# Transformer layer: two feed-forward blocks around mixed differential and masked attention

A Trainium2 kernel in raw Bass, and a series of changes to it. Each change is traced through the code, then its result is given.

The kernel runs one layer over 256 rows of width 2048: a half-weight feed-forward block, four groups of heads in two attention kinds, an output projection and a second feed-forward block. SP streams weight pieces into the four slots of `w_raw`; the scalar engine writes a rounded high part to `w_hi`, the vector engine the remainder to `w_lo`, and the tensor engine sums three products per unit in PSUM. Inside the loop over hidden columns, seven products P1 to P7, some over sums of blocks, replace eight for part of the contraction. Pool applies the q/k norm gains and the partial rotary turn. Counting semaphores order everything: `raw_landed`, `hi_ready`, `lo_ready` and `units_used` carry the weights, `bank_free` the PSUM banks, and `rows_ready`, `rows_turned` and `turn_split` the activations.

## The inputs

The reference program's inputs, by name, type and shape:

~~~text
x: float32 [1, 256, 2048]
ffn1_norm: float32 [1, 2048]
ffn1_w_in: float32 [1, 2048, 11264]
ffn1_w_out: float32 [1, 5632, 2048]
mix_norm: float32 [1, 2048]
w_in: float32 [1, 2048, 6144]
a_q_norm: float32 [1, 128]
a_k_norm: float32 [1, 128]
b_q_norm: float32 [1, 64]
b_k_norm: float32 [1, 64]
lambda_q1: float32 [1, 64]
lambda_k1: float32 [1, 64]
lambda_q2: float32 [1, 64]
lambda_k2: float32 [1, 64]
a_out_norm: float32 [1, 128]
b_out_norm: float32 [1, 128]
w_out: float32 [1, 2048, 2048]
ffn2_norm: float32 [1, 2048]
ffn2_w_in: float32 [1, 2048, 11264]
ffn2_w_out: float32 [1, 5632, 2048]
~~~

## The kernel

This version passes the check below. Parts that the changes do not touch are left out, as marked.

~~~python
from contextlib import ExitStack
import numpy as np
import concourse.bass as bass
from concourse import mybir
ALU = mybir.AluOpType
ACT = mybir.ActivationFunctionType
F32 = mybir.dt.float32
F32R = mybir.dt.float32r
I32 = mybir.dt.int32
AX_X = mybir.AxisListType.X
P = 128
SEQ = 256
TT = SEQ // P
D = 2048
FF = 5632
HD = 128
SUB = 64
NC = 512
KT = 4
KD = D // P
KF = FF // P
EPS = 1e-6
ROPE_THETA = 500000.0
PATTERNS = ((128, 1), (512, 4), (2048, 16))
SCALE_A = HD ** -0.5
SCALE_B = SUB ** -0.5
LAMBDA_INIT = 0.8 - 0.6 * float(np.exp(-0.3 * 0))
MASKED = -1e30
ROOT_MAGIC = 0x5F3759DF
RAW = 4
RING = 4
UK = 2
PARTS_D = [KT] * (KD // KT)
PARTS_F = [KT] * 8 + [3] * 4
assert sum(PARTS_F) == KF and len(PARTS_F) % RAW == 0
UNITS_D, UNITS_F = 2 * len(PARTS_D), 2 * len(PARTS_F)
FFN_ITERS = FF // NC
HEADS_C = NC // HD
GROUP_AT = (2, 3, 0, 1)
GROUPS = len(GROUP_AT)
IN_UNITS = 20
IN_LOOPS = FFN_ITERS - 1
IN_FIRST = 16
IN_PIECES = ((0, 0), (0, 1), (0, 2), (0, 3), (1, 3), (1, 0), (1, 1), (1, 2))
IN_FREED = (2, 4, 6, 11, 14, 16, 18, 20)
IN_RAW = ((0, 0, 2), (0, 2, 2), (1, 0, 2), (1, 2, 2), (2, 0, 2), (2, 2, 2),
# ... lines 47 to 49 left out
SUM_OF = {P5: 1, P7: 2, P6: 3, P4: 4}
assert len(IN_RAW) == IN_UNITS and IN_UNITS % RING == 0
B_GROUPS = 2
HEADS = GROUPS * HEADS_C
B_HEADS = B_GROUPS * HEADS_C
SEG = 3 * len(PARTS_D)
N_IN, N_OUT, N_QKV, N_PROJ = FFN_ITERS * 8, 4 * len(PARTS_F), GROUPS * SEG, 4 * len(PARTS_D)
PROJ_ORDER = [(c, j) for j in range(3) for c in (0, 1)] + [(2, 0), (2, 1), (2, 2), (0, 3), (1, 3), (2, 3)] + [(3, j) for j in range(4)]
PROJ_BANK = (0, 1, 2, 1)
PIECE = np.cumsum([0, N_IN, N_OUT, N_QKV, N_PROJ, N_IN, N_OUT]).tolist()
UNITS_IN = IN_FIRST + IN_LOOPS * IN_UNITS
UNIT = np.cumsum([0, UNITS_IN, 2 * N_OUT, 2 * N_QKV, 2 * N_PROJ, UNITS_IN, 2 * N_OUT]).tolist()
READS = np.cumsum([[0, 0, 0], [FFN_ITERS, 0, 0], [2, 2, 0], [6, 6, 0], [1, 2, 1], [FFN_ITERS, 0, 0], [2, 2, 0]], axis=0).tolist()
IN1, OUT1, QKV, PROJ, IN2, OUT2 = range(6)
ROWS = np.cumsum([0, 4, FFN_ITERS, 4, 4, 4, FFN_ITERS]).tolist()
R_NORM1, R_FFN1, R_NORMX, R_MIX, R_NORM2, R_FFN2 = range(6)
TAIL = (0, 1, 1, 1, 1, 1, 2, 1, 1, 1, 1, 1, 1, 1, 2)
assert len(TAIL) == SEG + 3 and sum(TAIL) <= 2 * PROJ_ORDER.index((0, 3))
assert sum(TAIL[:SEG - 1]) <= 2 * PROJ_ORDER.index((2, 0))
XG_TURN = {21: 0, 24: 1, 27: 2}
XG_UPDATE = {23: 0, 25: 1, 27: 2, 35: 3}
XG_SQUARE = {24: 0, 26: 1, 29: 2}
# ... lines 72 to 83 left out
N_ROPE = 2 * TT * 16 + 2 * TT * 8
N_CONST = P + TT * SEQ + N_ROPE
def hybrid_layer_kernel(nc, x, ffn1_norm, ffn1_w_in, ffn1_w_out, mix_norm, w_in, a_q_norm, a_k_norm, b_q_norm,
# ... lines 87 to 90 left out
    def tiled(w):
        return w[0].rearrange("(c p) n -> p c n", p=P)
    with ExitStack() as ctx:
        def sb(name, shape, dt=F32, stack=ctx):
            return stack.enter_context(nc.sbuf_tensor(name, shape, dt))
        def sem(name):
            return ctx.enter_context(nc.semaphore(name))
# ... lines 98 to 105 left out
        h_lo = sb("h_lo", [P, KD, SEQ], F32R)
        w_raw = sb("w_raw", [P, RAW, KT, NC])
        w_hi = sb("w_hi", [P, RING, UK, NC], F32R)
        w_lo = sb("w_lo", [P, RING, UK, NC], F32R)
        gains = sb("gains", [P, 4 * HD + 2 * SUB])
        dump = sb("dump", [P, NC], mybir.dt.bfloat16)
        sumsq = sb("sumsq", [P, TT, 4])
        rstd = sb("rstd", [P, TT])
        lam = sb("lam", [P, 4])
        root = sb("root", [P, 104])
        with ExitStack() as hidden:
            act_hi = sb("act_hi", [P, KF, SEQ], F32R, hidden)
            act_lo = sb("act_lo", [P, KF, SEQ], F32R, hidden)
        with ExitStack() as attention:
            mix_hi = sb("mix_hi", [P, KD, SEQ], F32R, attention)
            mix_lo = sb("mix_lo", [P, KD, SEQ], F32R, attention)
            qkv = sb("qkv", [P, 2, 3, TT, NC], F32, attention)
            squares = sb("squares", [P, TT, NC], F32, attention)
            rot = sb("rot", [P, 4, P], F32, attention)
            masked = sb("masked", [P, TT, SEQ], F32, attention)
            mask = sb("mask", [P, TT, SEQ], F32, attention)
            probs = sb("probs", [P, 2, TT, SEQ], F32, attention)
            weights = sb("weights", [P, TT, SEQ], F32, attention)
            qk_t = sb("qk_t", [P, 2, SEQ], F32, attention)
            w_t = sb("w_t", [P, TT, SEQ], F32, attention)
            head_sq = sb("head_sq", [P, TT, HD], F32, attention)
            head_ss = sb("head_ss", [P, TT * HEADS_C], F32, attention)
            head_rstd = sb("head_rstd", [P, TT * HEADS_C], F32, attention)
            lam_in = sb("lam_in", [P, 4, SUB], F32, attention)
            lam_prod = sb("lam_prod", [P, 2, SUB], F32, attention)
            qk_ss = sb("qk_ss", [P, TT * 8], F32, attention)
            qk_rstd = sb("qk_rstd", [P, TT * 8], F32, attention)
            row_max = sb("row_max", [P, 4], F32, attention)
            neg_max = sb("neg_max", [P, 4], F32, attention)
            row_sum = sb("row_sum", [P, 4], F32, attention)
            row_inv = sb("row_inv", [P, 2, 4], F32, attention)
            neg_lam_inv = sb("neg_lam_inv", [P, 2], F32, attention)
        acc = [ctx.enter_context(nc.psum_tensor(f"acc{i}", [P, TT, NC], F32)) for i in range(2)]
        turn = [ctx.enter_context(nc.psum_tensor(f"turn{i}", [P, TT * NC], F32)) for i in range(2)]
# ... lines 145 to 184 left out
        partial_added = sem("partial_added")
        up_ready = sem("up_ready")
        gated = sem("gated")
        lam_sums = sem("lam_sums")
        lam_exps = sem("lam_exps")
        qk_squared = sem("qk_squared")
        qk_summed = sem("qk_summed")
        qk_scaled = sem("qk_scaled")
        qk_normed = sem("qk_normed")
        qk_turned = sem("qk_turned")
        qk_t_ready = sem("qk_t_ready")
        scored = sem("scored")
        max_ready = sem("max_ready")
        probs_ready = sem("probs_ready")
        weights_ready = sem("weights_ready")
        w_turned = sem("w_turned")
        w_t_ready = sem("w_t_ready")
        head_done = sem("head_done")
        head_moved = sem("head_moved")
        head_copied = sem("head_copied")
        stored = sem("stored")
        def place(stage, q):
            if stage == PROJ:
                return PROJ_BANK[q], PROJ_BANK[:q].count(PROJ_BANK[q])
            return q % 2, q // 2
        def wait_read(eng, stage, q):
            b, before = place(stage, q)
            eng.wait_ge(bank_free[b], READS[stage][b] + before + 1)
        def turned_at(s):
            u, phase = divmod(s, 3)
            return phase == 2 and (u == HEADS or u % HEADS_C == 1 and u > 1)
        def unit_k(parts, v):
            k0, count = sum(parts[:v // 2]), parts[v // 2]
            return (k0 + UK, count - UK) if v % 2 else (k0, UK)
        def tail():
            return [(SEG * (GROUPS - 1) + i, sum(TAIL[:i]), count) for i, count in enumerate(TAIL)]
# ... lines 221 to 223 left out
        def _(sp):
            def load(src, col, k0, count, slot, freed=None):
                if freed is not None:
                    sp.wait_ge(lo_ready, freed)
                sp.dma_start(w_raw[:, slot % RAW, 0:count, :],
                             src[:, k0:k0 + count, bass.ds(col, NC)]).then_inc(raw_landed[slot % RAW], 16)
            def load_chunk(src, col, parts, stage, p0, first=0):
                for j in range(first, len(parts)):
                    load(src, col, sum(parts[:j]), parts[j], j, 2 * (p0 + j - RAW + 1) + UNIT[stage])
            def load_first(src, s_in, first=0):
                for n in range(first, 2 * len(PARTS_D)):
                    load(src, n // len(PARTS_D) * FF, n % len(PARTS_D) * KT, KT, n, UNIT[s_in] + 2 * (n - RAW + 1))
            def load_in(src, s_in, i):
                base = UNIT[s_in] + IN_FIRST
                for n, (half, piece) in enumerate(IN_PIECES):
                    if n >= RAW:
                        freed = i * IN_UNITS + (base + IN_FREED[n - RAW])
                    else:
                        freed = i * IN_UNITS + (base - IN_UNITS + IN_FREED[n + RAW])
                    load(src, i * NC + (NC + half * FF), piece * KT, KT, n, freed)
            def ffn(w1, w2, s_in, s_out, gain):
                gate_up = tiled(w1)
                if s_in == IN2:
                    load_first(gate_up, s_in)
                with sp.Fori(0, IN_LOOPS) as i:
                    load_in(gate_up, s_in, i)
                down = tiled(w2)
                for j in range(RAW):
                    load(down, 0, sum(PARTS_F[:j]), PARTS_F[j], j, UNIT[s_out] - IN_UNITS + IN_FREED[j + RAW])
                if gain is not None:
                    sp.wait_ge(units_used, UNIT[s_out] - IN_UNITS + P7 + 1)
                    sp.dma_start(gain_row[:, :], gain.to_broadcast([P, D])).then_inc(gain_landed, 16)
                load_chunk(down, 0, PARTS_F, s_out, 0, RAW)
                with sp.Fori(1, 4) as n:
                    load_chunk(down, n * NC, PARTS_F, s_out, n * len(PARTS_F))
            gate_up1 = tiled(ffn1_w_in)
            for c in range(4):
                cols = slice(c * NC, (c + 1) * NC)
                sp.dma_start(x_sb[:, :, cols], x_dram[:, :, cols]).then_inc(x_landed[c], 16)
                sp.dma_start(gain_row[:, cols], ffn1_norm[:, cols].to_broadcast([P, NC])).then_inc(x_landed[c], 16)
                if c:
                    load(gate_up1, 0, KT * (c - 1), KT, c - 1)
            load(gate_up1, 0, KT * 3, KT, 3)
            sp.dma_start(cst[:, P:P + N_ROPE], consts[:, P + TT * SEQ:N_CONST]).then_inc(const_landed, 16)
            for gain, dst in ((a_q_norm, g_aq), (a_k_norm, g_ak), (a_out_norm, g_ao), (b_out_norm, g_bo),
                              (b_q_norm, g_bq), (b_k_norm, g_bk)):
                sp.dma_start(dst, gain.to_broadcast([P, gain.shape[1]])).then_inc(const_landed, 16)
            for n, vec in enumerate((lambda_q1, lambda_k1, lambda_q2, lambda_k2)):
                sp.dma_start(lam_in[:, n, :], vec.to_broadcast([P, SUB])).then_inc(const_landed, 16)
            load_first(gate_up1, IN1, RAW)
            ffn(ffn1_w_in, ffn1_w_out, IN1, OUT1, mix_norm)
            qkv_w = tiled(w_in)
            for g in range(GROUPS):
                base = (GROUP_AT[g] // 2) * 3 * (D // 2) + (GROUP_AT[g] % 2) * NC
                for kind in range(3):
                    load_chunk(qkv_w, base + kind * (D // 2), PARTS_D, QKV, SEG * g + 4 * kind)
                if g == 0:
                    sp.wait_ge(units_used, UNIT[QKV])
                    sp.dma_start(mask[:, :, :], consts[:, P:P + TT * SEQ]
                                 .rearrange("p (t s) -> p t s", t=TT)).then_inc(mask_landed, 16)
            sp.wait_ge(rows_ready, ROWS[R_MIX])
            sp.dma_start(gain_row[:, :], ffn2_norm.to_broadcast([P, D])).then_inc(gain_landed, 16)
            proj_w = tiled(w_out)
            for n, (c, j) in enumerate(PROJ_ORDER):
                load(proj_w, c * NC, GROUP_AT[j] * KT, KT, n, 2 * (n - RAW + 1) + UNIT[PROJ])
            ffn(ffn2_w_in, ffn2_w_out, IN2, OUT2, None)
            for c in range(4):
                wait_read(sp, OUT2, c)
                sp.dma_start(out_dram[:, :, c * NC:(c + 1) * NC],
                             x_sb[:, :, c * NC:(c + 1) * NC]).then_inc(stored, 16)
            sp.wait_ge(stored, 64)
        @block.tensor
        def _(pe):
            def unit(u, slot, k0, count, lhs, bank, first, last):
                pe.wait_ge(lo_ready, u + 1)
                for kk in range(count):
                    for t in range(TT):
# ... lines 301 to 304 left out
                        mm = nc.tensor.matmul(o, lo, w_hi[:, slot, kk, :], start=False,
                                              stop=last and kk == count - 1)
                mm.then_inc(units_used, 1)
            def chunk(parts, u0, vs, lhs, bank, split=None):
                for v in vs:
                    if split is not None and v % 2 == 0:
                        pe.wait_ge(turn_split, split + v // 2 + 1)
                    k0, count = unit_k(parts, v)
                    unit(u0 + v, v % RING, k0, count, lhs, bank, v == 0, v == 2 * len(parts) - 1)
            def bank_wait(stage, b, uses):
                if not isinstance(uses, int) or READS[stage][b] + uses:
                    pe.wait_ge(bank_free[b], uses + READS[stage][b])
            def turn_rows(r, buf, split, pair=None):
                pair = buf if pair is None else pair
                pe.wait_ge(rows_ready, r + 1)
                if split is not None:
                    pe.wait_ge(turn_split, split)
                for k in range(4):
                    for t in range(TT):
                        mm = nc.tensor.transpose(turn4[pair][:, k, t * P:(t + 1) * P],
                                                 rows[:, buf, t, k * P:(k + 1) * P], ident)
                mm.then_inc(rows_turned, 1)
            h, act = (h_hi, h_lo), (act_hi, act_lo)
            def in_unit(u0, v, k0, count, bank, start, stop):
                unit(u0 + v, v % RING, k0, count, h, bank, start, stop)
            def form(u0, v, lhs, o, start, stop):
                pe.wait_ge(lo_ready, u0 + v + 1)
                hi, lo = lhs
                for kk in range(UK):
                    nc.tensor.matmul(o, hi[:, kk, :], w_hi[:, v % RING, kk, :], start=start and kk == 0, stop=False)
                    nc.tensor.matmul(o, hi[:, kk, :], w_lo[:, v % RING, kk, :], start=False, stop=False)
                    mm = nc.tensor.matmul(o, lo[:, kk, :], w_hi[:, v % RING, kk, :], start=False,
                                          stop=stop and kk == UK - 1)
                mm.then_inc(units_used, 1)
            def block_of(k0, t):
                return tuple(a[:, k0:k0 + UK, t * P:(t + 1) * P] for a in h)
            def sum_of(n):
                return s_hi[:, n - 1], s_lo[:, n - 1]
            def hidden_first(s_in, r0):
                u0 = UNIT[s_in]
                bank_wait(s_in, 0, 0)
                if s_in == IN1:
                    chunk(PARTS_D, u0, range(1), h, 0, r0 - 4)
                    turn_rows(r0 - 2, xg_at[2], r0 - 3)
                    chunk(PARTS_D, u0, range(1, 4), h, 0, r0 - 4)
                else:
                    chunk(PARTS_D, u0, range(4), h, 0, r0 - 4)
                turn_rows(r0 - 1, 0, r0 - 1)
                chunk(PARTS_D, u0, range(4, 8), h, 0, r0 - 4)
                bank_wait(s_in, 1, 0)
                chunk(PARTS_D, u0 + 8, range(8), h, 1)
            def hidden(s_in, i, r0, n):
                u0 = i * IN_UNITS + (UNIT[s_in] + IN_FIRST)
                copies = i * 3 + 3 * IN_LOOPS * n
                bank_wait(s_in, 0, i + 1)
                for v in range(4):
                    in_unit(u0, v, 2 * v, UK, 0, v == 0, False)
                pe.wait_ge(s_ready, n + 1)
                turn_rows(i + r0, 0, i + r0)
                for v in range(4, 6):
                    in_unit(u0, v, 2 * v, UK, 0, False, False)
                if s_in == IN2:
                    pe.wait_ge(bank_free[2], READS[s_in][2])
                form(u0, P1, block_of(KD - 4, 0), partial[0], True, True)
                form(u0, P5, sum_of(1), partial[1], True, True)
                form(u0, P2, block_of(KD - 2, 0), banks[0][:, 0, :], False, True)
                pe.wait_ge(partial_copied, copies + 1)
                form(u0, P6, sum_of(2), partial[0], True, True)
                form(u0, P4, block_of(KD - 2, 1), banks[0][:, 1, :], False, True)
                form(u0, P3, sum_of(4), banks[1][:, 0, :], True, False)
                pe.wait_ge(partial_copied, copies + 2)
                form(u0, P7, sum_of(3), partial[0], True, True)
                for v in range(P7 + 1, IN_UNITS):
                    k0 = 2 * (v - P7 - 1) if v < IN_UNITS - 1 else KD - 5
                    count = IN_RAW[v][2]
                    pe.wait_ge(lo_ready, u0 + v + 1)
                    for kk in range(count):
                        for t in range(TT):
                            hi, lo = (a[:, k0 + kk, t * P:(t + 1) * P] for a in h)
                            o = banks[1][:, t, :]
                            begun = t == 0 or v > P7 + 1 or kk > 0
                            nc.tensor.matmul(o, hi, w_hi[:, v % RING, kk, :], start=not begun, stop=False)
                            nc.tensor.matmul(o, hi, w_lo[:, v % RING, kk, :], start=False, stop=False)
                            mm = nc.tensor.matmul(o, lo, w_hi[:, v % RING, kk, :], start=False,
                                                  stop=v == IN_UNITS - 1 and kk == count - 1)
                    mm.then_inc(units_used, 1)
            def down(s_out, i, r0, turns):
                for b in range(2):
                    u0 = i * (2 * UNITS_F) + UNIT[s_out] + b * UNITS_F
                    bank_wait(s_out, b, i)
                    chunk(PARTS_F, u0, range(4), act, b)
                    if b < turns:
                        r = i * 2 + (r0 + FFN_ITERS - 1 + b)
                        turn_rows(r, b, r - b)
                    chunk(PARTS_F, u0, range(4, 20), act, b)
                    pe.wait_ge(turn_split, r0 + FFN_ITERS)
                    chunk(PARTS_F, u0, range(20, UNITS_F), act, b)
            def ffn(s_in, s_out, r0, n, final):
                hidden_first(s_in, r0)
                with pe.Fori(0, IN_LOOPS) as i:
                    hidden(s_in, i, r0, n)
                if final:
                    down(s_out, 0, r0, 1)
                    down(s_out, 1, r0, 0)
                else:
                    with pe.Fori(0, 2) as i:
                        down(s_out, i, r0, 2)
            def turn_qk(u):
                g, n = divmod(u, HEADS_C)
                pe.wait_ge(qk_normed, 2 * g + 2)
                if u >= 2:
                    pe.wait_ge(head_copied, u - 1)
                for a in range(2):
                    for t in range(TT):
# ... lines 419 to 421 left out
            def scores(u):
                pe.wait_ge(qk_t_ready, u + 1)
                if u:
                    pe.wait_ge(probs_ready, u)
                subs = 2 if u < B_HEADS else 1
                width = HD // subs
# ... lines 428 to 433 left out
            def turn_weights(u):
                pe.wait_ge(weights_ready, u + 1)
                src = weights if u < B_HEADS else probs[:, 0]
                for kt in range(TT):
# ... lines 438 to 492 left out
            for g in range(GROUPS):
                for j in range(SEG):
                    q = 3 * g + j // 4
                    if j % 4 == 0:
                        bank_wait(QKV, q % 2, q // 2)
                    chunk(PARTS_D, UNIT[QKV] + 8 * q, range(2 * (j % 4), 2 * (j % 4) + 2), h, q % 2,
                          ROWS[R_NORMX] if q == 0 else None)
# ... lines 500 to 514 left out
        def _(act):
            def split_hi(stage, first, last, parts):
                for v in range(first, last):
                    u = UNIT[stage] + v
                    count = unit_k(parts, v % (2 * len(parts)))[1]
                    act.wait_ge(raw_landed[v // 2 % RAW], (PIECE[stage] // RAW + v // 2 // RAW + 1) * 16)
                    if u >= RING:
                        act.wait_ge(units_used, u - RING + 1)
                    k0 = v % 2 * UK
                    nc.scalar.activation(w_hi[:, v % RING, 0:count, :], w_raw[:, v // 2 % RAW, k0:k0 + count, :],
                                         ACT.Copy).then_inc(hi_ready, 1)
            def split_in_hi(s_in, i, n, first, last):
                for v in range(first, last):
                    later, w = divmod(v, IN_UNITS)
                    piece, k0, count = IN_RAW[w]
                    if w in SUM_OF:
                        act.wait_ge(sum_ready, i * 4 + (4 * IN_LOOPS * n + SUM_OF[w]))
                    else:
                        act.wait_ge(raw_landed[piece % RAW],
                                    i * 32 + (PIECE[s_in] // RAW + 2 * later + piece // RAW + 3) * 16)
                    act.wait_ge(units_used, i * IN_UNITS + (UNIT[s_in] + IN_FIRST + v - RING + 1))
                    nc.scalar.activation(w_hi[:, v % RING, 0:count, :], w_raw[:, piece % RAW, k0:k0 + count, :],
                                         ACT.Copy).then_inc(hi_ready, 1)
            def turn_split_hi(r, dst, k, pair):
                act.wait_ge(rows_turned, r + 1)
                nc.scalar.activation(dst[:, bass.ds(k, 4), :], turn4[pair], ACT.Copy).then_inc(turn_hi, 1)
            def square_x(n, c):
                for t in range(TT):
                    before = 2 * (4 * n + c) + t
                    if before:
                        act.wait_ge(x_squared, before)
                    nc.scalar.activation(dump[:, :], x_sb[:, t, c * NC:(c + 1) * NC],
                                         ACT.Square, accum_out=sumsq[:, t, c:c + 1]).then_inc(x_squared, 1)
            def copy_partial(s_in, i):
                act.wait_ge(units_used, i * IN_UNITS + (UNIT[s_in] + IN_FIRST + P1 + 1))
                nc.scalar.activation(rows[:, 0, 0, :], partial[0], ACT.Copy).then_inc(partial_copied, 1)
            def silu(s_in, i):
                act.wait_ge(bank_free[0], i + (READS[s_in][0] + 2))
                for t in range(TT):
                    s = nc.scalar.activation(rows[:, 0, t, :], rows[:, 0, t, :], ACT.Silu, scale=rstd[:, t:t + 1])
                s.then_inc(gated, 1)
            def hidden(s_in, i, n):
                split_in_hi(s_in, i, n, 8, 10)
                copy_partial(s_in, i)
                split_in_hi(s_in, i, n, 10, 18)
                silu(s_in, i)
                split_in_hi(s_in, i, n, 18, 24)
            def ffn(s_in, s_out, r0, n, updated, final):
                split_hi(s_in, 4, 6, PARTS_D)
                updated()
                square_x(2 * n, 3)
                split_hi(s_in, 6, 8, PARTS_D)
                turn_split_hi(r0 - 1, h_hi, 12, 0)
                split_hi(s_in, 8, 9, PARTS_D)
                act.wait_ge(turn_split, r0)
                nc.scalar.activation(rows[:, 1, 0, :].rearrange("p (k s) -> p k s", s=SEQ), turn4[0][:, 0:UK, :],
                                     ACT.Copy).then_inc(half_copied, 1)
                split_hi(s_in, 9, 10, PARTS_D)
                act.wait_ge(s_raw_ready, n + 1)
                nc.scalar.activation(s_hi[:, :, :, :].rearrange("p f k s -> p (f k s)"),
                                     rows[:, 0, :, :].rearrange("p t n -> p (t n)"), ACT.Copy).then_inc(s_hi_ready, 1)
                split_hi(s_in, 10, 12, PARTS_D)
                act.wait_ge(s_ready, n + 1)
                act.wait_ge(rstd_ready, 2 * n + 1)
                act.wait_ge(units_used, UNIT[s_in] + UNITS_D)
                for t in range(TT):
                    s = nc.scalar.activation(rows[:, 0, t, :], acc[0][:, t, :], ACT.Silu, scale=rstd[:, t:t + 1])
                s.then_inc(bank_free[0], 1)
                split_hi(s_in, 12, 20, PARTS_D)
                with act.Fori(0, IN_LOOPS) as i:
                    split_in_hi(s_in, i, n, 4, 8)
                    turn_split_hi(i + r0, act_hi, i * 4, 0)
                    hidden(s_in, i, n)
                for c in range(4):
                    first = c * UNITS_F
                    split_hi(s_out, first + 4, first + 6, PARTS_F)
                    if c and not final:
                        wait_read(act, s_out, c - 1)
                        square_x(2 * n + 1, c - 1)
                    split_hi(s_out, first + 6, first + 8, PARTS_F)
                    r = r0 + FFN_ITERS - 1 + c
                    if c == 0:
                        turn_split_hi(r, act_hi, KF - 4, 0)
                    elif not final:
                        turn_split_hi(r, h_hi, 4 * (c - 1), xg_at[c - 1])
                    last = first + UNITS_F if final and c == 3 else first + UNITS_F + 4
                    split_hi(s_out, first + 8, last, PARTS_F)
            def copy_chunk(q):
                g, kind = divmod(q, 3)
                act.wait_ge(units_used, UNIT[QKV] + UNITS_D * (q + 1))
                if g >= 2:
                    if kind < 2:
# ... lines 607 to 609 left out
                for t in range(TT):
                    s = nc.scalar.activation(qkv[:, g % 2, kind, t, :], acc[q % 2][:, t, :], ACT.Copy,
                                             scale=rstd[:, t:t + 1])
                s.then_inc(bank_free[q % 2], 1)
                if kind < 2:
                    m = 2 * g + kind
                    if m:
                        act.wait_ge(qk_summed, m)
                    wait_read(act, QKV, q)
                    nc.scalar.activation(squares[:, :, :], qkv[:, g % 2, kind, :, :], ACT.Square).then_inc(qk_squared, 1)
            def copy_qk_t(u):
                act.wait_ge(qk_turned, u + 1)
                if u:
                    act.wait_ge(scored, u)
                nc.scalar.activation(qk_t[:, :, :], qk_turn, ACT.Copy).then_inc(qk_t_ready, 1)
            def exps(u):
                act.wait_ge(max_ready, u + 1)
                if u:
                    act.wait_ge(w_turned, u)
                    act.wait_ge(weights_ready, u)
                subs = 2 if u < B_HEADS else 1
                for c in range(subs):
                    for t in range(TT):
                        i = TT * c + t
                        src = masked[:, t, :] if subs == 1 else score[:, c, t, :]
                        s = nc.scalar.activation(probs[:, c, t, :], src, ACT.Exp, bias=neg_max[:, i:i + 1],
                                                 scale=SCALE_A if subs == 1 else SCALE_B,
                                                 accum_out=row_sum[:, i:i + 1])
                s.then_inc(probs_ready, 1)
            def copy_w_t(u):
                act.wait_ge(w_turned, u + 1)
                if u:
                    act.wait_ge(head_done, u)
                nc.scalar.activation(w_t[:, :, :], w_turn, ACT.Copy).then_inc(w_t_ready, 1)
            def copy_head(u):
                g, n = divmod(u, HEADS_C)
                act.wait_ge(head_done, u + 1)
                if n == 0:
                    act.wait_ge(rows_turned, ROWS[R_MIX] + max(g - 1, 0))
                    act.wait_ge(rows_ready, ROWS[R_MIX] + g)
                if u:
                    act.wait_ge(head_copied, u)
# ... lines 652 to 723 left out
        def _(dve):
            chain = [0]
            def link(ins):
                chain[0] += 1
                ins.then_inc(dve_chain, 1)
                dve.wait_ge(dve_chain, chain[0])
# ... lines 730 to 737 left out
            def split_in_lo(s_in, i, first, last):
                for v in range(first, last):
                    piece, k0, count = IN_RAW[v % IN_UNITS]
                    dve.wait_ge(hi_ready, i * IN_UNITS + (UNIT[s_in] + IN_FIRST + v + 1))
                    nc.vector.tensor_tensor(w_lo[:, v % RING, 0:count, :], w_raw[:, piece % RAW, k0:k0 + count, :],
                                            w_hi[:, v % RING, 0:count, :].bitcast(F32),
                                            ALU.subtract).then_inc(lo_ready, 1)
            def weight_sum(o, a, b, op):
                nc.vector.tensor_tensor(o, a, b, op).then_inc(sum_ready, 1)
            def turn_split_lo(r, dst_hi, dst_lo, k, pair):
                dve.wait_ge(turn_hi, r + 1)
                nc.vector.tensor_tensor(dst_lo[:, bass.ds(k, 4), :], turn4[pair],
                                        dst_hi[:, bass.ds(k, 4), :].bitcast(F32),
                                        ALU.subtract).then_inc(turn_split, 1)
# ... lines 752 to 766 left out
            def norm_factor(n):
                dve.wait_ge(x_squared, 8 * (n + 1))
                link(nc.vector.tensor_reduce(rstd[:, :], sumsq[:, :, :], AX_X, ALU.add))
                inverse_root(rstd[:, :], rstd[:, :], D, rstd_ready, n + 1)
            def gain_x(r, c, turned):
                if turned:
                    dve.wait_ge(rows_turned, turned)
                cols = slice(c * NC, (c + 1) * NC)
                nc.vector.tensor_tensor(rows[:, xg_at[c], :, :], x_sb[:, :, cols],
                                        gain_row[:, cols].unsqueeze(1).to_broadcast([P, TT, NC]),
                                        ALU.mult).then_inc(rows_ready, 1)
            def add(o, psum, other):
                return nc.vector.tensor_tensor(o, psum, other, ALU.add)
            def hidden(s_in, i, n, r):
                u0 = UNIT[s_in] + IN_FIRST
                g_0, g_1 = (w_raw[:, 3, k:k + UK, :] for k in (0, UK))
                u_0, u_1 = (w_raw[:, 0, k:k + UK, :] for k in (0, UK))
                sums = i * 4 + 4 * IN_LOOPS * n
                copies = i * 3 + 3 * IN_LOOPS * n
                done = i + (IN_LOOPS * n + 1)
                split_in_lo(s_in, i, 4, 7)
                dve.wait_ge(raw_landed[0], i * 32 + (PIECE[s_in] // RAW + 4) * 16)
                weight_sum(g_0, u_0, g_0, ALU.subtract)
                weight_sum(u_0, u_1, u_0, ALU.subtract)
                turn_split_lo(r, act_hi, act_lo, i * 4, 0)
                split_in_lo(s_in, i, 7, 8)
                weight_sum(g_0, u_1, g_0, ALU.subtract)
                split_in_lo(s_in, i, 8, 9)
                dve.wait_ge(sum_ready, sums + 3)
                weight_sum(g_1, g_1, g_0, ALU.subtract)
                split_in_lo(s_in, i, 9, 13)
                dve.wait_ge(units_used, i * IN_UNITS + (u0 + P6 + 1))
                dve.wait_ge(partial_copied, copies + 1)
                add(rows[:, 1, 0, :], partial[0], rows[:, 0, 0, :]).then_inc(partial_copied, 1)
                split_in_lo(s_in, i, 13, 16)
                dve.wait_ge(units_used, i * IN_UNITS + (u0 + P7 + 1))
                dve.wait_ge(partial_copied, copies + 2)
                add(rows[:, 0, 1, :], partial[0], rows[:, 1, 0, :]).then_inc(partial_copied, 1)
                add(rows[:, 1, 0, :], partial[1], rows[:, 1, 0, :])
                split_in_lo(s_in, i, 16, 17)
                dve.wait_ge(partial_copied, copies + 3)
                add(rows[:, 1, 1, :], partial[1], rows[:, 0, 1, :]).then_inc(partial_added, 1)
                dve.wait_ge(partial_added, done)
                add(rows[:, 0, :, :], acc[0][:, :, :], rows[:, 0, :, :]).then_inc(bank_free[0], 1)
                split_in_lo(s_in, i, 17, 24)
                dve.wait_ge(units_used, i * IN_UNITS + (u0 + IN_UNITS))
                add(rows[:, 1, :, :], acc[1][:, :, :], rows[:, 1, :, :]).then_inc(up_ready, 1)
                dve.wait_ge(up_ready, done)
                dve.wait_ge(gated, done)
                for t in range(TT):
                    s = nc.vector.scalar_tensor_tensor(rows[:, 0, t, :], rows[:, 1, t, :], rstd[:, t:t + 1],
                                                       rows[:, 0, t, :], ALU.mult, ALU.mult)
                s.then_inc(rows_ready, 1)
# ... lines 820 to 829 left out
            def split_sums(n):
                dve.wait_ge(s_hi_ready, n + 1)
                nc.vector.tensor_tensor(s_lo[:, :, :, :].rearrange("p f k s -> p (f k s)"),
                                        rows[:, 0, :, :].rearrange("p t n -> p (t n)"),
                                        s_hi[:, :, :, :].rearrange("p f k s -> p (f k s)").bitcast(F32),
                                        ALU.subtract).then_inc(s_ready, 1)
            def update_x(stage, c, units, weight):
                dve.wait_ge(units_used, UNIT[stage] + units)
                bank = place(stage, c)[0]
                for t in range(TT):
                    o = x_sb[:, t, c * NC:(c + 1) * NC]
                    s = nc.vector.scalar_tensor_tensor(o, banks[bank][:, t, :], weight, o, ALU.mult, ALU.add)
                s.then_inc(bank_free[bank], 1)
                wait_read(dve, stage, c)
            def ffn(s_in, s_out, r0, n, final):
                split_lo(s_in, 4, 8, PARTS_D)
                turn_split_lo(r0 - 1, h_hi, h_lo, 12, 0)
                norm_factor(2 * n)
                split_lo(s_in, 8, 9, PARTS_D)
                activation_sums(n)
                split_lo(s_in, 9, 10, PARTS_D)
                split_sums(n)
                split_lo(s_in, 10, 20, PARTS_D)
                if n == 0:
                    lambda_sums()
                dve.wait_ge(bank_free[0], READS[s_in][0] + 1)
                dve.wait_ge(units_used, UNIT[s_in] + 2 * UNITS_D)
                for t in range(TT):
                    s = nc.vector.scalar_tensor_tensor(rows[:, 0, t, :], acc[1][:, t, :], rstd[:, t:t + 1],
                                                       rows[:, 0, t, :], ALU.mult, ALU.mult)
                s.then_inc(rows_ready, 1)
                with dve.Fori(0, IN_LOOPS) as i:
                    hidden(s_in, i, n, i + r0)
                for c in range(4):
                    first = c * UNITS_F
                    split_lo(s_out, first + 4, first + 8, PARTS_F)
                    r = r0 + FFN_ITERS - 1 + c
                    if c == 0:
                        turn_split_lo(r, act_hi, act_lo, KF - 4, 0)
                    elif not final:
                        turn_split_lo(r, h_hi, h_lo, 4 * (c - 1), xg_at[c - 1])
                    last = first + UNITS_F if final and c == 3 else first + UNITS_F + 4
                    split_lo(s_out, first + 8, last, PARTS_F)
                    update_x(s_out, c, UNITS_F * (c + 1), 0.5)
                    if not final:
                        if c == 0:
                            dve.wait_ge(gain_landed, 16)
                        gain_x(r + 1, c, r)
            def lambda_sums():
                dve.wait_ge(const_landed, 16 * 11)
                pairs = lam_in[:, :, :].rearrange("p (n two) d -> p n two d", two=2)
                link(nc.vector.tensor_tensor(lam_prod[:, :, :], pairs[:, :, 0, :], pairs[:, :, 1, :], ALU.mult))
                nc.vector.tensor_reduce(lam[:, 0:2], lam_prod[:, :, :], AX_X, ALU.add).then_inc(lam_sums, 1)
                link(nc.vector.tensor_scalar(g_bo, g_bo, 1.0 - LAMBDA_INIT, None, ALU.mult))
            def negative_lambda():
                dve.wait_ge(lam_exps, 1)
                link(nc.vector.tensor_tensor(lam[:, 0:1], lam[:, 3:4], lam[:, 2:3], ALU.subtract))
                link(nc.vector.tensor_scalar(lam[:, 1:2], lam[:, 0:1], -LAMBDA_INIT, None, ALU.add))
            def scale_qk(m):
# ... lines 889 to 903 left out
            def maxima(u):
# ... lines 905 to 907 left out
                if u >= B_HEADS:
# ... lines 909 to 911 left out
                    nc.vector.tensor_scalar(neg_max[:, 0:TT], row_max[:, 0:TT], -SCALE_A, None,
                                            ALU.mult).then_inc(max_ready, 1)
                else:
                    link(nc.vector.tensor_reduce(row_max[:, :], score.rearrange("p c t s -> p (c t) s"), AX_X, ALU.max))
# ... lines 916 to 947 left out
            def attention_step(s):
                u, phase = divmod(s, 3)
                if phase == 1 and u < HEADS:
                    maxima(u)
# ... lines 952 to 962 left out
            def turn_mixed(s):
                g = s // 3 // HEADS_C - 1
                turn_split_lo(ROWS[R_MIX] + g, mix_hi, mix_lo, 4 * g, 0)
# ... lines 966 to 1016 left out
                    turn_split_lo(ROWS[R_NORM2] + c, h_hi, h_lo, 4 * c, 0)
            ffn(IN2, OUT2, ROWS[R_FFN2], 1, True)
        @block.gpsimd
        def _(pool):
            chain = [0]
            def link(ins):
                chain[0] += 1
                ins.then_inc(pool_chain, 1)
                pool.wait_ge(pool_chain, chain[0])
            pool.wait_ge(const_landed, 16 * 11)
            for m in range(2 * GROUPS):
                g, kind = divmod(m, 2)
                width = SUB if g < B_GROUPS else HD
                heads, half = NC // width, width // 8
                gain = (g_bq, g_bk)[kind] if g < B_GROUPS else (g_aq, g_ak)[kind]
                cos, sin = rope[g < B_GROUPS]
                whole = qkv[:, g % 2, kind, :, :].rearrange("p t (h d) -> p (t h) d", d=width)
                pool.wait_ge(qk_scaled, m + 1)
                link(nc.gpsimd.tensor_tensor(whole, whole, gain.unsqueeze(1).to_broadcast([P, TT * heads, width]),
                                             ALU.mult))
                rows4 = qkv[:, g % 2, kind, :, :].rearrange("p t (h d) -> p t h d", d=width)
                x1, x2 = rows4[:, :, :, 0:half], rows4[:, :, :, half:2 * half]
                temps = [rot[:, n, :].rearrange("p (t h r) -> p t h r", t=TT, h=heads) for n in range(4)]
                for n, (v, f) in enumerate(((x1, cos), (x2, sin), (x2, cos), (x1, sin))):
                    s = nc.gpsimd.tensor_tensor(temps[n], v, f.unsqueeze(2).to_broadcast([P, TT, heads, half]), ALU.mult)
                link(s)
                nc.gpsimd.tensor_tensor(x1, temps[0], temps[1], ALU.subtract)
                nc.gpsimd.tensor_tensor(x2, temps[2], temps[3], ALU.add).then_inc(qk_normed, 1)
_INS = ["x", "ffn1_norm", "ffn1_w_in", "ffn1_w_out", "mix_norm", "w_in", "a_q_norm", "a_k_norm", "b_q_norm",
        "b_k_norm", "lambda_q1", "lambda_k1", "lambda_q2", "lambda_k2", "a_out_norm", "b_out_norm", "w_out",
        "ffn2_norm", "ffn2_w_in", "ffn2_w_out"]
def kernel(**inputs):
    import concourse.bacc as bacc
    from concourse.bass_utils import run_bass_kernel_spmd
# ... lines 1051 to 1053 left out
    args = [nc.dram_tensor(n, a.shape, mybir.dt.from_np(a.dtype), kind="ExternalInput").ap()
            for n, a in arrays.items()]
    out = nc.dram_tensor("out_y", (1, SEQ, D), F32, kind="ExternalOutput").ap()
# ... lines 1057 to 1060 left out
~~~

## The check

Each version is built for the chip and then run in the instruction-level simulator with its race detector on. The run must end, and the outputs must be finite and agree with the reference within bounds. A version can fail by a data race (a PSUM bank conflict among them), a semaphore race, a deadlock, NaN or inf, wrong values, a read of memory that it has not written, or a refusal by the build. The simulator fills memory that was never written with NaN and refuses most reads of bytes that still belong to an earlier tile.

## Change 1, to the kernel above

~~~diff
--- before.py
+++ after.py
@@ -112,7 +112,8 @@
         sumsq = sb("sumsq", [P, TT, 4])
         rstd = sb("rstd", [P, TT])
         lam = sb("lam", [P, 4])
-        root = sb("root", [P, 104])
+        root = sb("root", [P, 96])
+        gain_col = sb("gain_col", [P, 4])
         with ExitStack() as hidden:
             act_hi = sb("act_hi", [P, KF, SEQ], F32R, hidden)
             act_lo = sb("act_lo", [P, KF, SEQ], F32R, hidden)
@@ -132,6 +133,8 @@
             head_ss = sb("head_ss", [P, TT * HEADS_C], F32, attention)
             head_rstd = sb("head_rstd", [P, TT * HEADS_C], F32, attention)
             lam_in = sb("lam_in", [P, 4, SUB], F32, attention)
+            turns_a = sb("turns_a", [P, 2, 4, TT, HD // 8], F32, attention)
+            turns_b = sb("turns_b", [P, 2, 4, TT, SUB // 8], F32, attention)
             lam_prod = sb("lam_prod", [P, 2, SUB], F32, attention)
             qk_ss = sb("qk_ss", [P, TT * 8], F32, attention)
             qk_rstd = sb("qk_rstd", [P, TT * 8], F32, attention)
@@ -191,6 +194,7 @@
         qk_summed = sem("qk_summed")
         qk_scaled = sem("qk_scaled")
         qk_normed = sem("qk_normed")
+        col_ready = sem("col_ready")
         qk_turned = sem("qk_turned")
         qk_t_ready = sem("qk_t_ready")
         scored = sem("scored")
@@ -268,6 +272,12 @@
             for gain, dst in ((a_q_norm, g_aq), (a_k_norm, g_ak), (a_out_norm, g_ao), (b_out_norm, g_bo),
                               (b_q_norm, g_bq), (b_k_norm, g_bk)):
                 sp.dma_start(dst, gain.to_broadcast([P, gain.shape[1]])).then_inc(const_landed, 16)
+            for n, gain in enumerate((a_q_norm, a_k_norm)):
+                sp.dma_start(gain_col[:, n:n + 1], gain.rearrange("o d -> d o")).then_inc(const_landed, 16)
+            for n, gain in enumerate((b_q_norm, b_k_norm)):
+                for c in range(2):
+                    sp.dma_start(gain_col[SUB * c:SUB * (c + 1), TT + n:TT + n + 1],
+                                 gain.rearrange("o d -> d o")).then_inc(const_landed, 16)
             for n, vec in enumerate((lambda_q1, lambda_k1, lambda_q2, lambda_k2)):
                 sp.dma_start(lam_in[:, n, :], vec.to_broadcast([P, SUB])).then_inc(const_landed, 16)
             load_first(gate_up1, IN1, RAW)
@@ -621,7 +631,12 @@
                 act.wait_ge(qk_turned, u + 1)
                 if u:
                     act.wait_ge(scored, u)
-                nc.scalar.activation(qk_t[:, :, :], qk_turn, ACT.Copy).then_inc(qk_t_ready, 1)
+                if u == 0:
+                    act.wait_ge(col_ready, 3)
+                for a in range(2):
+                    n = a + (TT if u < B_HEADS else 0)
+                    s = nc.scalar.activation(qk_t[:, a, :], qk_turn[:, a, :], ACT.Copy, scale=gain_col[:, n:n + 1])
+                s.then_inc(qk_t_ready, 1)
             def exps(u):
                 act.wait_ge(max_ready, u + 1)
                 if u:
@@ -1023,22 +1038,33 @@
                 chain[0] += 1
                 ins.then_inc(pool_chain, 1)
                 pool.wait_ge(pool_chain, chain[0])
-            pool.wait_ge(const_landed, 16 * 11)
+            pool.wait_ge(const_landed, 16 * 17)
+            nc.gpsimd.memset(gain_col[0:HD // 4, 0:2], 1.0).then_inc(col_ready, 1)
+            for c in range(2):
+                nc.gpsimd.memset(gain_col[SUB * c:SUB * c + SUB // 4, 2:4], 1.0).then_inc(col_ready, 1)
+            pool.wait_ge(col_ready, 3)
+            pool.wait_ge(units_used, UNIT[QKV])
+            for turns, (cos, sin), norms in ((turns_a, rope[0], (g_aq, g_ak)), (turns_b, rope[1], (g_bq, g_bk))):
+                half = turns.shape[4]
+                for kind, gain in enumerate(norms):
+                    g_1, g_2 = (gain[:, half * n:half * (n + 1)].unsqueeze(1).to_broadcast([P, TT, half]) for n in range(2))
+                    for n, (f, g) in enumerate(((cos, g_1), (sin, g_2), (cos, g_2), (sin, g_1))):
+                        s = nc.gpsimd.tensor_tensor(turns[:, kind, n, :, :], f, g, ALU.mult)
+            link(s)
             for m in range(2 * GROUPS):
                 g, kind = divmod(m, 2)
                 width = SUB if g < B_GROUPS else HD
                 heads, half = NC // width, width // 8
-                gain = (g_bq, g_bk)[kind] if g < B_GROUPS else (g_aq, g_ak)[kind]
-                cos, sin = rope[g < B_GROUPS]
-                whole = qkv[:, g % 2, kind, :, :].rearrange("p t (h d) -> p (t h) d", d=width)
+                turns = turns_b if g < B_GROUPS else turns_a
+                if m:
+                    pool.wait_ge(qk_normed, m)
                 pool.wait_ge(qk_scaled, m + 1)
-                link(nc.gpsimd.tensor_tensor(whole, whole, gain.unsqueeze(1).to_broadcast([P, TT * heads, width]),
-                                             ALU.mult))
                 rows4 = qkv[:, g % 2, kind, :, :].rearrange("p t (h d) -> p t h d", d=width)
                 x1, x2 = rows4[:, :, :, 0:half], rows4[:, :, :, half:2 * half]
                 temps = [rot[:, n, :].rearrange("p (t h r) -> p t h r", t=TT, h=heads) for n in range(4)]
-                for n, (v, f) in enumerate(((x1, cos), (x2, sin), (x2, cos), (x1, sin))):
-                    s = nc.gpsimd.tensor_tensor(temps[n], v, f.unsqueeze(2).to_broadcast([P, TT, heads, half]), ALU.mult)
+                for n, v in enumerate((x1, x2, x2, x1)):
+                    f = turns[:, kind, n, :, :].unsqueeze(2).to_broadcast([P, TT, heads, half])
+                    s = nc.gpsimd.tensor_tensor(temps[n], v, f, ALU.mult)
                 link(s)
                 nc.gpsimd.tensor_tensor(x1, temps[0], temps[1], ALU.subtract)
                 nc.gpsimd.tensor_tensor(x2, temps[2], temps[3], ALU.add).then_inc(qk_normed, 1)
~~~

The q/k norm gains move out of Pool's multiply into premultiplied tables `turns_a`/`turns_b` and a `gain_col` scale in `copy_qk_t`, with six more loads counted on `const_landed` and `root` narrowed. Two things are to be checked: whether every wait on `const_landed` covers the loads its reader needs, and whether `rot` and `qkv` are ordered between successive passes of Pool's loop.

SP puts on `const_landed` one rope load, six gain loads, six loads into `gain_col` and four into `lam_in`: 17 loads, 272 counts. Pool waits for `16 * 17`, so its memsets and tables follow them all, and `copy_qk_t` reads `gain_col` behind `act.wait_ge(col_ready, 3)`. `lambda_sums` waits for only 176. Before it, `split_sums` waits for `s_hi_ready`, raised after `split_hi(s_in, 8, 9, PARTS_D)` has seen `raw_landed[0]` at 32: a 128-partition piece that SP issued after the `lam_in` loads. By the Trainium skill, "DMA: Bandwidth & Descriptors", an engine's completion write lands after its earlier writes; the piece spans all 16 engines, so `lam_in` and `g_bo` are in.

Pass m - 1 of Pool's loop ends with the add over `temps[2]` and `temps[3]`, which raises `qk_normed` to m. Pass m awaits m before it rewrites `rot`. It reads `qkv` slice (`g % 2`, `kind`) behind `pool.wait_ge(qk_scaled, m + 1)`, while pass m - 1 wrote another slice. `link(s)` separates the reads of `x1` and `x2` from their rewriting.

Verdict: it passes the check.

Result: the version passed the check.

## Change 2, on top of change 1

~~~diff
--- before.py
+++ after.py
@@ -891,7 +891,7 @@
                             dve.wait_ge(gain_landed, 16)
                         gain_x(r + 1, c, r)
             def lambda_sums():
-                dve.wait_ge(const_landed, 16 * 11)
+                dve.wait_ge(const_landed, 16 * 17)
                 pairs = lam_in[:, :, :].rearrange("p (n two) d -> p n two d", two=2)
                 link(nc.vector.tensor_tensor(lam_prod[:, :, :], pairs[:, :, 0, :], pairs[:, :, 1, :], ALU.mult))
                 nc.vector.tensor_reduce(lam[:, 0:2], lam_prod[:, :, :], AX_X, ALU.add).then_inc(lam_sums, 1)
~~~

The wait on `const_landed` at the head of `lambda_sums` is raised from 16 * 11 to 16 * 17. Two things are to be checked: whether the loads issued on `const_landed` add up to exactly the count that `lambda_sums` awaits, and whether that count covers the four `lam_in` loads and the load into `g_bo`.

In the version it starts from, SP increments `const_landed` by 16 in five places: the load of `cst[:, P:P + N_ROPE]` once, the loop over `g_aq` to `g_bk` six times, the loop over `(a_q_norm, a_k_norm)` twice, the nested loop over `(b_q_norm, b_k_norm)` four times, and the loop over the lambda vectors four times. That is 1 + 6 + 2 + 4 + 4 = 17 loads and 272 counts, equal to `16 * 17`. Ahead of them SP issues the `x_sb` and `gain_row` parts and the first four weight pieces, the pieces with `freed` left at None, so SP passes no wait before the seventeenth load. The vector engine's wait can therefore be met without anything that the vector engine does later.

Each load adds at most 16 to the semaphore, so 272 is reached only when all 17 have delivered their full count. The four `lam_in` rows read by the product over `pairs` are among them. So is `g_bo`, the fourth gain load, which `lambda_sums` rescales in place by `1.0 - LAMBDA_INIT`. Both reads follow complete data.

Verdict: it passes the check.

Result: the version passed the check.

## Change 3, to the kernel above

~~~diff
--- before.py
+++ after.py
@@ -876,7 +876,7 @@
                             dve.wait_ge(gain_landed, 16)
                         gain_x(r + 1, c, r)
             def lambda_sums():
-                dve.wait_ge(const_landed, 16 * 11)
+                dve.wait_ge(const_landed, 16 * 17)
                 pairs = lam_in[:, :, :].rearrange("p (n two) d -> p n two d", two=2)
                 link(nc.vector.tensor_tensor(lam_prod[:, :, :], pairs[:, :, 0, :], pairs[:, :, 1, :], ALU.mult))
                 nc.vector.tensor_reduce(lam[:, 0:2], lam_prod[:, :, :], AX_X, ALU.add).then_inc(lam_sums, 1)
~~~

The wait on `const_landed` in `lambda_sums` is raised from 16 * 11 to 16 * 17, and the loads stay as they are. Two things are to be checked: whether the wait covers every load into `lam_in` and `g_bo`, and whether the DMAs that increment `const_landed` can bring it to the awaited value.

The loads on `const_landed` are one for the rope tables, six for the gains, among them `g_bo`, and four for the rows of `lam_in`. Eleven loads at 16 make 176, and `lambda_sums` needs no byte beyond theirs. As far as coverage goes, a wait for `16 * 17` lies above every load it has to cover.

The awaited value is 272, and SP issues these eleven DMAs once, outside any `Fori` loop, so the semaphore stops at 176, 96 short. The vector engine stands at the head of `lambda_sums`, inside `ffn` for n == 0, before its `s.then_inc(rows_ready, 1)` and before its loop of `hidden`.

The tensor engine finishes the first block, and in trip 0 its `turn_rows(i + r0, 0, i + r0)` waits for that `rows_ready`. The scalar engine, in `split_in_hi`, waits on `sum_ready`, which `weight_sum` raises only in the vector engine's `hidden`. Pool waits on `qk_scaled` for chunks that follow this block. SP's loads wait on `lo_ready`, also raised by the vector engine. Nobody can add to `const_landed`, so the run cannot end.

Verdict: it deadlocks.

Result: the version deadlocked.

~~~text
DeadlockException: Deadlock detected!
simulate(): machine quiescent with 20 timeline(s) still parked — deadlock:
  core 0 I-1070: parked on SemWait { wait: SyncWait { sync_type: semaphore, id: 118, ant_name: Some("rows_ready"), wait_mode: sem_ge_reg, wait_value: None, wait_reg: Some("PE_tmp_1066") }, receive_overhead_ns: 12 }
  core 0 I-5941: parked on SemWait { wait: SyncWait { sync_type: semaphore, id: 130, ant_name: Some("sum_ready"), wait_mode: sem_ge_reg, wait_value: None, wait_reg: Some("Activation_tmp_5937") }, receive_overhead_ns: 4 }
  core 0 I-7742: parked on SemWait { wait: SyncWait { sync_type: semaphore, id: 105, ant_name: Some("const_landed"), wait_mode: sem_ge_imm, wait_value: Some(272), wait_reg: None }, receive_overhead_ns: 7 }
[cut]
~~~

## Change 4, on top of change 2

~~~diff
--- before.py
+++ after.py
@@ -1056,8 +1056,6 @@
                 width = SUB if g < B_GROUPS else HD
                 heads, half = NC // width, width // 8
                 turns = turns_b if g < B_GROUPS else turns_a
-                if m:
-                    pool.wait_ge(qk_normed, m)
                 pool.wait_ge(qk_scaled, m + 1)
                 rows4 = qkv[:, g % 2, kind, :, :].rearrange("p t (h d) -> p t h d", d=width)
                 x1, x2 = rows4[:, :, :, 0:half], rows4[:, :, :, half:2 * half]
~~~

Pool's wait on `qk_normed` before each pass after the first is removed, leaving `qk_scaled` as the wait at the top of the loop. Two things are to be checked: whether the previous pass's reads of `rot` are complete before `temps` is written again, and whether the `qkv` slices a pass reads are ordered after their last writes.

Each pass of Pool's loop issues four multiplies into `temps[0]` to `temps[3]`, all in `rot`, then `link(s)`, then a subtract that reads `temps[0]` and `temps[1]` and an add that reads `temps[2]` and `temps[3]`. After the tables' own link, pass 0 links at `pool_chain` 2, which covers its four multiplies. The subtract and the add come behind that link. Pass 1 opens with `pool.wait_ge(qk_scaled, m + 1)`, a count of 2 for the vector engine's scaling of `qkv[:, 0, 1]`; pass 0 works on `qkv[:, 0, 0]`, so that signal does not stand for pass 0's completion. The multiply into `temps[0]` then rewrites `rot` with the subtract's read of it unwaited: an unordered write after read.

The `qkv` side holds. The slice that pass m reads still sits behind `qk_scaled` at m + 1, and pass m - 1 wrote the slice of another `kind` or another parity of `g`.

On the chip each Q7 core finishes its share of one instruction before the next, and these operands span all 128 partitions, so each core would meet its own rows in order. It is the check's demand for a wait that is broken.

Verdict: it fails with a data race.

Result: the version failed with a data race.

~~~text
RaceCondition: Single-core race (core 0)
WRITE(rot) without proper synchronization with prior op READ(rot) which is Pool instruction #29, but this WRITE is only synchronized with Pool instructions through #28.
Prior Instruction I-9528 :  PL TensorTensor wait:S[pool_chain]>=2 out=[dt.float32@qkv_set:[[6144, 128], [64, 16], [1, 8]]] in=[dt.float32@rot_set:[[512, 128], [1, 128]], dt.float32@rot_set+128:[[512, 128], [1, 128]]] op=AluOpType.subtract 
Current Instruction I-9531 :  PL TensorTensor wait:S[qk_scaled]>=2 out=[dt.float32@rot_set:[[512, 128], [1, 128]]] in=[dt.float32@qkv_set+1024:[[6144, 128], [64, 16], [1, 8]], dt.float32@turns_b_set+64:[[128, 128], [8, 2], [0, 8], [1, 8]]] op=AluOpType.mult 
~~~

## Change 5, on top of change 2

~~~diff
--- before.py
+++ after.py
@@ -1042,7 +1042,6 @@
             nc.gpsimd.memset(gain_col[0:HD // 4, 0:2], 1.0).then_inc(col_ready, 1)
             for c in range(2):
                 nc.gpsimd.memset(gain_col[SUB * c:SUB * c + SUB // 4, 2:4], 1.0).then_inc(col_ready, 1)
-            pool.wait_ge(col_ready, 3)
             pool.wait_ge(units_used, UNIT[QKV])
             for turns, (cos, sin), norms in ((turns_a, rope[0], (g_aq, g_ak)), (turns_b, rope[1], (g_bq, g_bk))):
                 half = turns.shape[4]
~~~

Pool no longer waits for `col_ready` to reach 3 after its three memsets of `gain_col`. Two things are to be checked: whether the first read of `gain_col` in `copy_qk_t` is still ordered after all three memsets, and whether the Pool instructions that follow, which fill `turns_a` and `turns_b`, are independent of the bytes the memsets write.

The three memsets of `gain_col` each raise `col_ready` by one, and `copy_qk_t` holds `act.wait_ge(col_ready, 3)` at u == 0 before its first `scale=gain_col[:, n:n + 1]`. Three is the sum of all three increments, so the scalar engine's read stays ordered after every memset.

By bytes, the tables are independent: `turns_a` and `turns_b` are other buffers than `gain_col`. The cores are another matter. The last memset covers `gain_col[64:80, 2:4]`; core k serves rows 16k to 16k + 15 of an instruction, counted from its start partition, so these 16 go to Q7 core 0. The first multiply into `turns_a` starts at partition 0 and spans 128, so core 4 writes partitions 64-79.

Core 4 has no share of that memset. The Trainium skill's "GPSIMD Engine Reference" says that nothing synchronises the cores between consecutive Pool instructions. The one wait left between the two, `pool.wait_ge(units_used, UNIT[QKV])`, counts 312 units of the tensor engine and says nothing about Pool's completion. Cores 0 and 4 may then write the same 16 partitions at once with nothing to order them, which is a hazard even at different bytes.

Verdict: it fails with a data race.

Result: the version failed with a data race.

~~~text
RaceCondition: Serialization hazard (Pool instruction with Q7 core 0 writing SBUF partitions 64-79 then Pool instruction with Q7 core 4 writing SBUF partitions 64-79): the earlier instruction is Pool instruction #7 and engine Pool is only synchronized with Pool instructions through #4 when the current instruction issues; two Q7 cores both reading, or both writing, the same 16 SBUF partitions at the same time can corrupt data and hang the Pool engine (seen on trn2 hardware). Make the Pool engine wait for the earlier instruction's completion before it issues the current one.
Earlier instruction:
I-9502 :  PL Memset out=[dt.float32@gain_col_set+258:[[4, 16], [1, 2]]] mode=Const constant=1065353216  update:S[col_ready]++1
Current instruction:
[cut]
~~~

## Change 6, to the kernel above

~~~diff
--- before.py
+++ after.py
@@ -340,40 +340,43 @@
                 return tuple(a[:, k0:k0 + UK, t * P:(t + 1) * P] for a in h)
             def sum_of(n):
                 return s_hi[:, n - 1], s_lo[:, n - 1]
-            def hidden_first(s_in, r0):
-                u0 = UNIT[s_in]
-                bank_wait(s_in, 0, 0)
-                if s_in == IN1:
-                    chunk(PARTS_D, u0, range(1), h, 0, r0 - 4)
-                    turn_rows(r0 - 2, xg_at[2], r0 - 3)
-                    chunk(PARTS_D, u0, range(1, 4), h, 0, r0 - 4)
-                else:
-                    chunk(PARTS_D, u0, range(4), h, 0, r0 - 4)
-                turn_rows(r0 - 1, 0, r0 - 1)
-                chunk(PARTS_D, u0, range(4, 8), h, 0, r0 - 4)
-                bank_wait(s_in, 1, 0)
-                chunk(PARTS_D, u0 + 8, range(8), h, 1)
-            def hidden(s_in, i, r0, n):
-                u0 = i * IN_UNITS + (UNIT[s_in] + IN_FIRST)
-                copies = i * 3 + 3 * IN_LOOPS * n
-                bank_wait(s_in, 0, i + 1)
+            def hidden(s_in, i, r0, n, first):
+                u0 = i * IN_UNITS + UNIT[s_in]
+                bank_wait(s_in, 0, i)
                 for v in range(4):
+                    if first and v % 2 == 0:
+                        pe.wait_ge(turn_split, r0 - 4 + v // 2 + 1)
                     in_unit(u0, v, 2 * v, UK, 0, v == 0, False)
-                pe.wait_ge(s_ready, n + 1)
-                turn_rows(i + r0, 0, i + r0)
+                    if first and s_in == IN1 and v == 0:
+                        turn_rows(r0 - 2, xg_at[2], r0 - 3)
+                turn_rows(i + (r0 - 1), 0, i + (r0 - 1))
+                if first:
+                    pe.wait_ge(turn_split, r0 - 1)
                 for v in range(4, 6):
                     in_unit(u0, v, 2 * v, UK, 0, False, False)
-                if s_in == IN2:
-                    pe.wait_ge(bank_free[2], READS[s_in][2])
+                if first:
+                    pe.wait_ge(turn_split, r0)
+                    if s_in == IN2:
+                        pe.wait_ge(bank_free[2], READS[s_in][2])
+                if n or not first:
+                    pe.wait_ge(partial_copied, i * 3 + 3 * FFN_ITERS * n)
                 form(u0, P1, block_of(KD - 4, 0), partial[0], True, True)
+                if first:
+                    pe.wait_ge(s_ready, n + 1)
+                if n or not first:
+                    pe.wait_ge(partial_added, i + FFN_ITERS * n)
                 form(u0, P5, sum_of(1), partial[1], True, True)
                 form(u0, P2, block_of(KD - 2, 0), banks[0][:, 0, :], False, True)
-                pe.wait_ge(partial_copied, copies + 1)
-                form(u0, P6, sum_of(2), partial[0], True, True)
+                pe.wait_ge(partial_copied, i * 3 + (3 * FFN_ITERS * n + 1))
+                form(u0, P6, sum_of(2), partial[0], False, True)
                 form(u0, P4, block_of(KD - 2, 1), banks[0][:, 1, :], False, True)
+                if first:
+                    bank_wait(s_in, 1, 0)
+                else:
+                    pe.wait_ge(rows_ready, i + r0)
                 form(u0, P3, sum_of(4), banks[1][:, 0, :], True, False)
-                pe.wait_ge(partial_copied, copies + 2)
-                form(u0, P7, sum_of(3), partial[0], True, True)
+                pe.wait_ge(partial_copied, i * 3 + (3 * FFN_ITERS * n + 2))
+                form(u0, P7, sum_of(3), partial[0], False, True)
                 for v in range(P7 + 1, IN_UNITS):
                     k0 = 2 * (v - P7 - 1) if v < IN_UNITS - 1 else KD - 5
                     count = IN_RAW[v][2]
@@ -400,9 +403,9 @@
                     pe.wait_ge(turn_split, r0 + FFN_ITERS)
                     chunk(PARTS_F, u0, range(20, UNITS_F), act, b)
             def ffn(s_in, s_out, r0, n, final):
-                hidden_first(s_in, r0)
-                with pe.Fori(0, IN_LOOPS) as i:
-                    hidden(s_in, i, r0, n)
+                hidden(s_in, 0, r0, n, True)
+                with pe.Fori(1, FFN_ITERS) as i:
+                    hidden(s_in, i, r0, n, False)
                 if final:
                     down(s_out, 0, r0, 1)
                     down(s_out, 1, r0, 0)
@@ -528,11 +531,12 @@
                     later, w = divmod(v, IN_UNITS)
                     piece, k0, count = IN_RAW[w]
                     if w in SUM_OF:
-                        act.wait_ge(sum_ready, i * 4 + (4 * IN_LOOPS * n + SUM_OF[w]))
+                        act.wait_ge(sum_ready, i * 4 + (4 * FFN_ITERS * n + SUM_OF[w]))
                     else:
                         act.wait_ge(raw_landed[piece % RAW],
-                                    i * 32 + (PIECE[s_in] // RAW + 2 * later + piece // RAW + 3) * 16)
-                    act.wait_ge(units_used, i * IN_UNITS + (UNIT[s_in] + IN_FIRST + v - RING + 1))
+                                    i * 32 + (PIECE[s_in] // RAW + 2 * later + piece // RAW + 1) * 16)
+                    if not isinstance(i, int) or UNIT[s_in] + v >= RING:
+                        act.wait_ge(units_used, i * IN_UNITS + (UNIT[s_in] + v - RING + 1))
                     nc.scalar.activation(w_hi[:, v % RING, 0:count, :], w_raw[:, piece % RAW, k0:k0 + count, :],
                                          ACT.Copy).then_inc(hi_ready, 1)
             def turn_split_hi(r, dst, k, pair):
@@ -546,10 +550,10 @@
                     nc.scalar.activation(dump[:, :], x_sb[:, t, c * NC:(c + 1) * NC],
                                          ACT.Square, accum_out=sumsq[:, t, c:c + 1]).then_inc(x_squared, 1)
             def copy_partial(s_in, i):
-                act.wait_ge(units_used, i * IN_UNITS + (UNIT[s_in] + IN_FIRST + P1 + 1))
+                act.wait_ge(units_used, i * IN_UNITS + (UNIT[s_in] + P1 + 1))
                 nc.scalar.activation(rows[:, 0, 0, :], partial[0], ACT.Copy).then_inc(partial_copied, 1)
             def silu(s_in, i):
-                act.wait_ge(bank_free[0], i + (READS[s_in][0] + 2))
+                act.wait_ge(bank_free[0], i + (READS[s_in][0] + 1))
                 for t in range(TT):
                     s = nc.scalar.activation(rows[:, 0, t, :], rows[:, 0, t, :], ACT.Silu, scale=rstd[:, t:t + 1])
                 s.then_inc(gated, 1)
~~~

The tensor engine's `hidden_first` is folded into `hidden` for all `FFN_ITERS` blocks, P6 and P7 now accumulate into `partial[0]`, and some scalar-engine counts are rebased. Two things are to be checked: whether `partial[0]` and the vector engine's adds count each product once, and whether unit and semaphore counts agree across the loads, `split_hi`, `split_in_lo` and the new `hidden`.

P6 and P7 now run with `start` False, so on the chip `partial[0]` would hold P1 + P6 and later P1 + P6 + P7. The vector engine still executes `add(rows[:, 1, 0, :], partial[0], rows[:, 0, 0, :])`, whose second term is the scalar engine's copy of P1. P1 would then be counted twice there. That add stands in the vector engine's loop, behind its wait on `bank_free[0]`, which the first block's Silu raises.

That Silu is where the counts part. The scalar engine's `ffn` keeps `act.wait_ge(units_used, UNIT[s_in] + UNITS_D)`, a count of 8, and then reads `acc[0]`. Eight units used to be the whole first chunk. Now they are six `in_unit` calls, P1 and P5. The ninth is P2, six matmuls into `banks[0][:, 0, :]`, the half of `acc[0]` that Silu reads at t == 0. Between P5 and P2 the tensor engine has only the `lo_ready` wait for P2's weights, which says nothing about Silu.

By the Trainium skill's "PSUM — Partial Sum Buffer", two engines on one bank and quadrant at once collide. Nothing orders P2's writes against this read, and it comes before the double count.

Verdict: it fails with a data race.

Result: the version failed with a data race.

~~~text
PsumBankConflict: PSUM bank conflict (core 0): Activation READ(acc0) and the earlier PE WRITE(acc0) both use PSUM bank 0, partitions 0-31, and nothing orders them: the earlier instruction is PE instruction #122 and engine Activation is only synchronized with PE instructions through #116. Two engines may not access one 2048-byte PSUM bank within the same 32-partition quadrant at the same time, reads included and whether or not their bytes overlap (here partitions 0-127 on PE and 0-127 on Activation): the bank is one single-ported RAM per partition and the hardware does not arbitrate. On trn2 the NEFF runs to completion and NRT reports TRAINIUM_NC_ERROR_TYPE_PSUM_COLLISION (NRT_EXEC_COMPLETED_WITH_ERR, code 1004), a colliding read can return corrupted data and a colliding Activation or DVE write is mostly dropped; measured for every pairing of a PE write, an Activation read or write and a DVE read or write in one block, clean across quadrants and across banks. Order the two with a semaphore wait, or put them on different banks. (neuron-cc's scheduler fences such pairs, in a pass concourse does not run; Tile serializes the accesses to each PSUM bank.)
[cut]
~~~
